# A change to a kernel

A Trainium2 kernel in raw Bass. Each change is traced through the code before it is run; then its result is given, and at the end why.

## The inputs

From the reference program:

~~~python
D_MODEL = 1024
BATCH = 1
SEQ = 512
DEPTH = 1
GRID_W = 64
NA_WIDTH = D_MODEL // 2
NA_HEADS = 8
NA_HEAD_DIM = NA_WIDTH // NA_HEADS
WIN_ROWS_MAX = 8
WIN_COLS = 16
POOL_WIDTH = D_MODEL - NA_WIDTH
POOL_WINDOWS = (2, 4, 8, 16)
POOL_GROUPS = len(POOL_WINDOWS)
POOL_GROUP_DIM = POOL_WIDTH // POOL_GROUPS
MIX_WIDTH = NA_WIDTH + POOL_WIDTH
IN_WIDTH = 3 * NA_WIDTH + POOL_WIDTH
D_FF = -(-8 * D_MODEL // (3 * 256)) * 256
EPS = 1e-6
HEAD_DIM = 64
N_HEADS = 8
N_KV_HEADS = 2
GROUP = N_HEADS // N_KV_HEADS
WINDOW = 128
BLOCK = 128
ATTN_SCALE = HEAD_DIM ** -0.5
ATTN_WIDTH = N_HEADS * HEAD_DIM
KV_WIDTH = N_KV_HEADS * HEAD_DIM
CONV_GROUPS = 8
CONV_WIDTH = CONV_GROUPS * 64
CONV_K = 3
IN_WIDTH_2 = ATTN_WIDTH + 2 * KV_WIDTH + 3 * CONV_WIDTH + 2 * D_MODEL
D_FF_2 = 2816
FFN_CONV_K = 3
NORM_EPS = 1e-5
_drawn_inputs = setup_inputs
def setup_inputs(seed=0):
    out = dict(first_inputs(seed))
    for name, value in second_inputs(seed + 1).items():
        if name != "x":
            out[name + "_2"] = value
    return out
def setup_inputs(seed=0):
    import zlib
    import numpy as np
    out = dict(_drawn_inputs(seed))
    spreads = {}
    factors = {'norm1_g': 3.579,
     'q_norm_g': 8.0,
     'k_norm_g': 8.0,
     'rpb': 5.164,
     'pool_scale': 4.05,
     'norm2_g': 3.542,
     'mix_norm_2': 3.828,
     'b_in_2': 3.375,
     'sinks_2': 64.0,
     'ffn_norm_2': 23.24,
     'final_norm_2': 7.721}
    for name, (base, spread) in spreads.items():
        noise = np.random.default_rng([zlib.crc32(name.encode()), seed]).standard_normal(out[name].shape)
        drawn = base * np.exp(spread * noise) if base else spread * noise
        out[name] = __import__('jax').numpy.asarray(drawn.astype(out[name].dtype))
    for name, factor in factors.items():
        out[name] = (out[name] * factor).astype(out[name].dtype)
    return out
~~~

## The kernel

This version passes the check below. Parts that the changes do not touch are left out, as marked.

~~~python
from contextlib import ExitStack
import concourse.bass as bass
from concourse import mybir
ALU = mybir.AluOpType
ACT = mybir.ActivationFunctionType
F32 = mybir.dt.float32
F32R = mybir.dt.float32r
AX_X = mybir.AxisListType.X
P = 128
MASKED = -1e30
def two_blocks(
    nc, x, norm1_g, w_in, q_norm_g, k_norm_g, rpb, w_pool, pool_scale, w_out, norm2_g, w_gate, w_up,
    w_down, mix_norm_2, w_in_2, b_in_2, sinks_2, conv_w_2, w_attn_branch_2, w_conv_branch_2,
    w_out_2, ffn_norm_2, w_up_2, ffn_conv_w_2, w_down_2, final_norm_2, out,
):
    T, D = x.shape[1], x.shape[2]
    KC = D // P
    NT = T // P
    F = w_gate.shape[2]
    FC = F // P
    assert (T, D, F, w_up_2.shape[2]) == (512, 1024, 2816, 2 * F)
    HALF = KC * P
    GROUPS = [(g, min(KC, FC - g)) for g in range(0, FC, KC)]
    HEADS, HD = 8, 64
    GRID = 64
    ROWS = T // GRID
    RB, CB = rpb.shape[2], rpb.shape[3]
    UNITS = 16
# ... lines 29 to 31 left out
    FFN_PANELS = FC + len(GROUPS) * D // 256
    IN2 = FFN1 + FFN_PANELS
    MIX2 = IN2 + 9
    OUT2 = MIX2 + 2 * KC
    FFN2 = OUT2 + D // 256
    PANELS = FFN2 + FFN_PANELS
    with ExitStack() as ctx:
        def sb(name, shape, dt=F32):
            return ctx.enter_context(nc.sbuf_tensor(name, shape, dt))
        def sem(name):
            return ctx.enter_context(nc.semaphore(name))
        ps = ctx.enter_context(nc.psum_tensor("ps", [P, 8, 512], F32))
# ... lines 44 to 73 left out
        mid = sb("mid", [P, 14400])
        vec_of = {}
        vec_loads = []
        V_ROWS = [0, 0, 0]
        def vector_rows(name, tile, src):
            vec_of[name] = sum(V_ROWS[:tile]) + V_ROWS[tile]
            vec_loads.append((tile, V_ROWS[tile], src))
            V_ROWS[tile] += src.shape[0]
# ... lines 82 to 88 left out
        Q_ROW = V_ROWS[0]
        V_ROWS[0] += 2
        taps = ffn_conv_w_2[0].rearrange("t (r c) -> t r c", c=P)
        FR = 2 * FC
# ... lines 93 to 95 left out
        NV = sum(V_ROWS)
        vec = sb("vec", [P, NV])
        def col(name, i=0):
            return vec[:, bass.ds(vec_of[name] + i, 1)]
# ... lines 100 to 106 left out
        PAD = 8
        U = T + 2 * PAD
# ... lines 109 to 112 left out
        BR = 256
# ... lines 114 to 123 left out
        CZ = T + 4
# ... lines 125 to 127 left out
        merged = mid[:, 0:4096]
        branch = mid[:, 4096:5120].rearrange("p (b s) -> p b s", b=2)
        gates = mid[:, 5120:6144].rearrange("p (b s) -> p b s", b=2)
# ... lines 131 to 144 left out
        mm_done = sem("mm_done")
        evacuated = sem("evacuated")
# ... lines 147 to 197 left out
        gate_done = sem("gate_done")
        mix_step = sem("mix_step")
# ... lines 200 to 213 left out
        def chunk(t, k):
            return t[:, bass.ds(k * T, T)]
        def low_of(t):
            return t.bitcast(F32)
        def bank(n, m):
            return ps[:, (2 * (n % 2) if n >= 0 else 6) + m, :]
        def static(n):
            return isinstance(n, int)
        def ffn_plan(base):
            plan, n = [], base
            for f0, nf in GROUPS:
                plan.append((n, n + nf, f0, nf))
                n += nf + D // 256
            return plan
        SPAN = UNITS + 3
        def beside(first, count, units):
            steps = [(n, m, k) for n in range(first, first + count) for m in range(2)
                     for k in range(0, KC, 2)]
            cut = [len(steps) * u // units for u in range(units + 1)]
            return [steps[a:b] for a, b in zip(cut, cut[1:])] + [[] for _ in range(SPAN - units)]
# ... lines 234 to 238 left out
        SUMS_AT = {0: (0, (0,)), 4: (1, (0,)), 5: (1, (1,)), 8: (2, (0,)), 9: (2, (1,)), 10: (2, (2,)),
                   12: (3, (0,)), 13: (3, (1,)), 14: (3, (2,)), 15: (3, (3,))}
        MEANS_AT, POOL_AT = {2: 0, 6: 1, 11: 2, 16: 3}, {4: 0, 8: 1, 13: 2, 18: 3}
        AFTER = 2
        BESIDE2 = beside(IN2 + 4, 5, SPAN) + [[] for _ in range(AFTER)]
        IN2_ORDER = (0, 1, 2, 3, 5, 7, 6, 8, 4)
        CONV_PART = {IN2 + 3: (0, 0), IN2 + 4: (1, 0), IN2 + 5: (2, 0),
                     IN2 + 6: (1, 1), IN2 + 7: (2, 1), IN2 + 8: (0, 1)}
        def ends(part):
            return [u for u, steps in enumerate(BESIDE2) for n, m, k in steps
                    if CONV_PART[n][0] == part and k == KC - 2]
        CX_END, CB_END = ends(2), [0, 0] + ends(0)
        CONV_AT = [(x + 1, x + 2, max(x + 3, y + 1), max(x + 3, y + 1) + 1) for x, y in zip(CX_END, CB_END)]
        def probs(p, u):
            return p[:, u % 4, :] if u % 4 < 2 else sq[:, u % 4 - 2, :]
        def unit1(u):
            return 2 * (u // 4) + u % 2, ((3, 0), (1, 2))[u // 2 % 2]
        def keys1(b):
            return (b - 1, b) if b else (0, 3)
        def unit2(u):
            return 2 * (u // 4) + u % 2, ((0, 1), (2, 3))[u // 2 % 2]
        assert (PANELS - 1) % 2 == 0
        Y_BANKS = (2, 4, 6, 0)
        def inner(ap):
            return ap.rearrange("p (w x) -> p w x", x=GRID)[:, :, 8:56].rearrange("p w (b c) -> p b w c", c=16)
        def border(ap):
            return ap.rearrange("p (w e c) -> p w e c", e=8, c=8)[:, :, 0:8:7, :]
        def rows_up(ap, dim):
            dims = [list(d) for d in ap.ap]
            offset = ap.offset + (ROWS - 1) * dims[dim][0]
            dims[dim][0] = -dims[dim][0]
            return bass.AP(ap.tensor, offset, dims)
        def inner_q(ap):
            return rows_up(ap[:, P:T].rearrange("p (b c w) -> p b w c", b=3, c=16), 2)
        def border_q(ap):
            return rows_up(ap[:, 0:P].rearrange("p (e c w) -> p w e c", e=2, c=8), 1)
        def by_chunk(ap):
            return ap.rearrange("p (w j c) -> p j w c", j=4, c=16)
        def twice(ap):
            return bass.AP(ap.tensor, ap.offset, [list(ap.ap[0]), [0, 2], list(ap.ap[-1])])
        block = ctx.enter_context(nc.Block())
        @block.sync
        def _(sp):
            def load_x(e):
                c = slice(e * D // 2, (e + 1) * D // 2)
                for t in range(NT):
                    sp.dma_start(x_in[:, t, c], x[0, t * P:(t + 1) * P, c]).then_inc(x_landed[e][t], 16)
            def load(n, s, srcs, chunks=KC):
                for m, src in enumerate(srcs):
                    if static(n) and (n, m) == (0, 1):
                        load_x(1)
                    if not static(n) or n >= 2:
                        sp.wait_ge(w_lo_ready, 2 * n + m - 3)
                    sp.dma_start(
                        w_stage[:, s, m * HALF:(m + 1) * HALF].rearrange("p (k c) -> p k c", c=P)[:, 0:chunks, :],
                        src.rearrange("(k p) c -> p k c", p=P)).then_inc(w_landed[s][m], 16)
            def cols(w, c):
                return w[:, bass.ds(c, P)]
            def load_pairs(n0, panels, w, c0):
                with sp.Fori(0, panels // 2) as i:
                    for j in range(2):
                        c = c0 + i * 512 + j * 256
                        load(n0 + 2 * i + j, (n0 + j) % 2, [cols(w, c), cols(w, c + P)],
                             w.shape[0] // P)
            def load_ffn(base, w_g, w_u, up0, w_d):
                for n0, nd, f0, nf in ffn_plan(base):
                    with sp.Fori(0, nf // 2) as i:
                        for j in range(2):
                            c = i * 256 + (f0 + j) * P
                            load(n0 + 2 * i + j, (n0 + j) % 2, [cols(w_g, c), cols(w_u, c + up0)])
                    load_pairs(nd, D // 256, w_d[f0 * P:(f0 + nf) * P, :], 0)
# ... lines 310 to 312 left out
            for tile, r, src in vec_loads[1:]:
                sp.dma_start(vec_rows[r:r + src.shape[0], tile, :], src).then_inc(vec_landed, 16)
            for i, g in enumerate((q_norm_g, k_norm_g)):
                for e in range(2):
                    sp.dma_start(vec_rows[Q_ROW + i:Q_ROW + i + 1, 0, e * HD:(e + 1) * HD], g)\
                      .then_inc(vec_landed, 16)
            sp.dma_start(sink[:, :], bass.AP(sinks_2.tensor, sinks_2.offset, [[0, P], [1, HEADS]]))\
              .then_inc(vec_landed, 16)
            for n in range(2, 4):
                load(IN1 + n, n % 2, [cols(w_in[0], n * 256), cols(w_in[0], n * 256 + P)])
            sp.wait_ge(bias_cleared, 1)
            run = (ROWS - 1) * CB + 16
            for c in range(16):
                for dst, shift, first in ((bias_in, c, 7), (bias_in_edge, 0, 15 - c)):
                    sp.dma_start(dst[c * ROWS:(c + 1) * ROWS, :, shift:shift + run],
                                 bass.AP(rpb.tensor, rpb.offset + first,
                                         [[CB, ROWS], [RB * CB, HEADS], [1, run]])).then_inc(bias_landed, 16)
            sp.dma_start(w_pool_sb[:, :, :], w_pool[0].rearrange("g c d -> c g d")).then_inc(pool_w_landed, 16)
            load_pairs(IN1 + 4, 4, w_in[0], 1024)
            load_pairs(OUT1, D // 256, w_out[0], 0)
            load_ffn(FFN1, w_gate[0], w_up[0], 0, w_down[0])
            for i, p in enumerate(IN2_ORDER):
                load(IN2 + i, (IN2 + i) % 2, [cols(w_in_2[0], 256 * p), cols(w_in_2[0], 256 * p + P)])
            with sp.Fori(0, KC) as i:
                c = i * P
                load(MIX2 + 2 * i, MIX2 % 2,
                     [cols(w_attn_branch_2[0], c), cols(w_conv_branch_2[0], c)], 4)
                load(MIX2 + 2 * i + 1, (MIX2 + 1) % 2,
                     [cols(w_in_2[0], c + 2304), cols(w_in_2[0], c + 2304 + D)])
            load_pairs(OUT2, D // 256, w_out_2[0], 0)
            load_ffn(FFN2, w_up_2[0], w_up_2[0], F, w_down_2[0])
            for t in range(NT):
                sp.wait_ge(y_vec, t + 1)
                sp.wait_ge(y_act, t + 1)
                sp.dma_start(out[0, t * P:(t + 1) * P, :], y_out[:, t, :]).then_inc(out_landed, 16)
            sp.wait_ge(out_landed, 16 * NT)
        @block.gpsimd
        def _(pool):
            def select(ap, in_, base, pattern, mult, cmp=ALU.is_ge, fill=MASKED):
                return pool.affine_select(out=ap, in_=in_, compare_op=cmp, fill=fill, base=base,
                                          pattern=pattern, channel_multiplier=mult)
            def low_part(n, s):
                for m in range(2):
                    pool.wait_ge(w_hi_ready, 2 * n + m + 1)
                    c = slice(m * HALF, (m + 1) * HALF)
                    pool.tensor_tensor(w_lo[:, s, c], w_stage[:, s, c], low_of(w_hi[:, s, c]),
                                       ALU.subtract).then_inc(w_lo_ready, 1)
            pool.memset(ident[:, :], 0.0).then_inc(const_step, 1)
            pool.wait_ge(const_step, 1)
            select(ident[:, :], ident[:, :], 0, [[-1, P]], 1, ALU.not_equal, 1.0).then_inc(const_step, 1)
# ... lines 363 to 409 left out
        def _(act):
            tile, r, src = vec_loads[0]
            act.dma_start(vec_rows[r:r + src.shape[0], tile, :], src).then_inc(norm1_landed, 16)
            def wait_apart(signal, value):
                act.wait_ge(signal, value)
                act.sem_inc(waits_passed, 1)
            def high_part(n, s, m):
                act.wait_ge(w_landed[s][m], 8 * n - 8 * s + 16)
                if not static(n) or n >= 2:
                    act.wait_ge(mm_done, 2 * n + m - 3)
                c = slice(m * HALF, (m + 1) * HALF)
                act.activation(w_hi[:, s, c], w_stage[:, s, c], ACT.Copy).then_inc(w_hi_ready, 1)
            def ahead(n, s, blocks=(0, 1)):
                if not static(n) or n + 2 < PANELS:
                    for m in blocks:
                        high_part(n + 2, s, m)
            def norm_chunk(r, m, par, gain):
                act.activation(chunk(h_hi, m), chunk(xT, m), ACT.Copy, scale=col(gain, m)).then_inc(x_scaled, 1)
                if r or m >= 2:
                    wait_apart(sq_added, KC * r + m - 1)
                act.activation(sq[:, par, :], chunk(xT, m), ACT.Square).then_inc(x_squared, 1)
            def norm_root(r):
                act.wait_ge(norm_summed, r + 1)
                e = 0 if r < 2 else 1
                act.activation(rms[:, :], ps[:, 4, :], ACT.Sqrt, scale=1.0 / D,
                               bias=eps[:, e:e + 1]).then_inc(norm_rooted, 1)
# ... lines 436 to 438 left out
            for m in range(KC):
                act.wait_ge(x_ready, m + 1)
                act.activation(chunk(h_hi, m), chunk(xT, m), ACT.Copy, scale=col("norm1", m)).then_inc(x_scaled, 1)
                if m < 2:
                    high_part(0, 0, m)
# ... lines 444 to 447 left out
            def qk_squares(n):
                for c in (2 * n, 2 * n + 1):
                    act.wait_ge(evacuated, c + 1)
                    if c >= 2:
                        act.wait_ge(qk_summed, c - 1)
                    act.activation(p1[:, c % 2, :], (q1 if c < 4 else k1)[:, c % 4, :],
                                   ACT.Square).then_inc(qk_squared, 1)
            act.wait_ge(eps_ready, 1)
            def qk_roots(n):
                for c in (2 * n, 2 * n + 1):
                    act.wait_ge(qk_summed, c + 1)
                    if c >= 2:
                        act.wait_ge(qk_ready, c - 1)
                    act.activation(pt1[:, c % 2, :], ps[:, 5 + c % 2, :], ACT.Sqrt,
                                   scale=1.0 if c < 4 else 1.0 / HD,
                                   bias=eps[:, 2:3] if c < 4 else eps[:, 0:1]).then_inc(qk_rooted, 1)
# ... lines 464 to 473 left out
            def exps(u, p):
                act.wait_ge(scores_read, u + 1)
                for i in range(2):
                    q = probs(p, u)[:, i * 256:(i + 1) * 256]
                    act.activation(q, q, ACT.Exp, scale=-1.0, bias=neg_max[:, u % 2, i:i + 1],
                                   accum_out=exp_sum[:, u % 2, i:i + 1]).then_inc(exp_done, 1)
            def copy_pt(u, pt):
                act.wait_ge(probs_turned, u + 1)
                if u >= 2:
                    act.wait_ge(pv_done, u - 1)
                act.activation(pt[:, u % 2, :], ps[:, 6, :], ACT.Copy).then_inc(pt_ready, 1)
            for u in range(SPAN):
# ... lines 486 to 489 left out
                if u >= 6 and u % 4 == 2:
                    a = (u - 6) // 4
                    act.wait_ge(pv_done, 4 * a + 4)
                    act.activation(inner(chunk(g_hi, a)), inner_q(ps[:, 7, :]), ACT.Copy)
                    act.activation(border(chunk(g_hi, a)), border_q(ps[:, 7, :]), ACT.Copy).then_inc(heads_hi, 1)
                for n, m, k in BESIDE1[u]:
                    if k == KC - 2:
# ... lines 497 to 502 left out
            def update_norm(n0, r, gain):
                with act.Fori(0, 2) as i:
                    for j in range(2):
                        n = n0 + 2 * i + j
                        for e in range(2):
                            m = 4 * i + 2 * j + e
                            if gain != "final":
                                ahead(n, (n0 + j) % 2, [e])
                            wait_apart(evacuated, 2 * n + e + 1)
                            if gain == "final":
                                act.activation(chunk(yT, m), chunk(xT, m), ACT.Copy, scale=col(gain, m))\
                                   .then_inc(y_scaled, 1)
                                wait_apart(sq_added, KC * r + m - 1)
                                act.activation(sq[:, e, :], chunk(xT, m), ACT.Square).then_inc(x_squared, 1)
                            else:
                                norm_chunk(r, m, e, gain)
            def ffn(base, r, second):
                done = FC if second else 0
                for gi, (n0, nd, f0, nf) in enumerate(ffn_plan(base)):
                    if gi == 0:
                        norm_root(r)
                    with act.Fori(0, nf // 2) as i:
                        for j in range(2):
# ... lines 526 to 529 left out
                            ahead(n, (n0 + j) % 2)
                            wait_apart(evacuated, 2 * n + 1)
                            if second:
                                c = f0 + j + 2 * i
                                act.activation(gate, f_in[:, j, 2:2 + T], ACT.Copy,
                                               scale=col("fconv2", c)).then_inc(f_tap_act, 1)
                                wait_apart(evacuated, 2 * n + 2)
                                act.activation(up, f_in[:, 2 + j, 2:2 + T], ACT.Copy,
                                               scale=col("fconv2", c + FC)).then_inc(f_tap_act, 1)
                                act.wait_ge(f_tap_vec, 4 * (f - FC) + 3)
                            act.activation(gate, gate, ACT.Silu).then_inc(f_silu, 1)
                            wait_apart(f_prod, f + 1)
                            act.activation(chunk(g_hi, 2 * i + j), up, ACT.Copy).then_inc(f_hi, 1)
                    if gi < len(GROUPS) - 1:
                        with act.Fori(0, 2) as i:
# ... lines 545 to 554 left out
            def add_bias(ap, n, m, b):
                act.wait_ge(evacuated, 2 * n + m + 1)
                act.activation(ap, ap, ACT.Identity, bias=col("b_in", b)).then_inc(in2_biased, 1)
            norm_root(2)
# ... lines 559 to 564 left out
            for u in range(SPAN + AFTER):
# ... lines 566 to 569 left out
                                   bias=sink[:, unit2(u)[0]:unit2(u)[0] + 1]).then_inc(sink_done, 1)
                if 2 <= u < UNITS + 2:
                    copy_pt(g - 2, pt2)
                if u >= 6 and u % 4 == 2:
                    a = (u - 6) // 4
                    act.wait_ge(pv_done, UNITS + 4 * a + 4)
                    act.activation(chunk(g_hi, a), ps[:, 7, :], ACT.Copy).then_inc(heads_hi, 1)
                for c, at in enumerate(CONV_AT):
                    if u == at[0]:
                        act.wait_ge(cz_ready, c + 1)
                        act.activation(cy[:, c % 2, :], cz[:, c % 2, 2:2 + T], ACT.Copy,
                                       scale=col("conv", 8 + c)).then_inc(tap_act, 1)
                    elif u == at[2]:
                        act.wait_ge(conv_gated, c + 1)
                        act.activation(chunk(g_hi, 4 + c), cy[:, c % 2, :], ACT.Copy).then_inc(conv_hi, 1)
                for n, m, k in BESIDE2[u]:
                    if k == KC - 2:
                        ahead(n, n % 2, [m])
                        part, half = CONV_PART[n]
                        if part == 2:
                            add_bias(cx[:, m, :], n, m, 14 + 2 * half + m)
            def gate_pair(m):
                for e in range(2):
                    wait_apart(evacuated, 2 * MIX2 + 4 * m + 3 + e)
                    act.activation(gates[:, e, :], gates[:, e, :], ACT.Sigmoid,
                                   bias=col("b_in", 18 + KC * e + m)).then_inc(gate_done, 1)
            def merged_high(m):
                act.wait_ge(mix_step, 3 * m + 3)
                act.activation(chunk(g_hi, m), chunk(merged, m), ACT.Copy).then_inc(merged_hi, 1)
            with act.Fori(0, KC - 1) as i:
                ahead(MIX2 + 2 * i, MIX2 % 2)
                gate_pair(i)
                ahead(MIX2 + 1 + 2 * i, (MIX2 + 1) % 2)
            ahead(OUT2 - 2, OUT2 % 2)
            for m in range(KC - 1):
                merged_high(m)
            gate_pair(KC - 1)
            ahead(OUT2 - 1, (OUT2 - 1) % 2)
            merged_high(KC - 1)
            update_norm(OUT2, 3, "ffn")
            ffn(FFN2, 3, True)
            act.wait_ge(norm_summed, 5)
            act.activation(rms_col[:, :], ps[:, 0, 0:NT], ACT.Sqrt, scale=1.0 / D, bias=eps[:, 1:2])\
               .then_inc(norm_rooted, 1)
            act.wait_ge(rs_ready, 5)
            for t in range(NT):
                act.wait_ge(y_turned, t + 1)
                act.activation(y_out[:, t, 0:512], ps[:, Y_BANKS[t], :], ACT.Copy, scale=rs_col[:, t:t + 1])\
                   .then_inc(y_act, 1)
        @block.vector
        def _(dve):
            def take_in(n, m, par, out):
                dve.wait_ge(mm_done, 2 * n + m + 1)
                dve.tensor_tensor(out, bank(par, m), rs[:, :], ALU.mult).then_inc(evacuated, 1)
            def add_squares(r, m, squares):
                dve.wait_ge(x_squared, KC * r + m + 1)
                if not static(m) or m:
                    dve.wait_ge(sq_added, KC * r + m)
                dve.wait_ge(sum_cleared, r + 1)
                dve.tensor_tensor(sq_sum[:, :], sq_sum[:, :], squares, ALU.add).then_inc(sq_added, 1)
            def x_low(r, m, gain):
                dve.wait_ge(x_scaled, KC * r + m + 1)
                dve.scalar_tensor_tensor(chunk(h_lo, m), chunk(xT, m), col(gain, m),
                                         low_of(chunk(h_hi, m)), ALU.mult, ALU.subtract)\
                   .then_inc(h_ready, 1)
            def norm_low(r, m, par, gain):
                x_low(r, m, gain)
                add_squares(r, m, sq[:, par, :])
            def norm_factor(r):
                dve.wait_ge(norm_rooted, r + 1)
                dve.reciprocal(rs[:, :], rms[:, :]).then_inc(rs_ready, 1)
                dve.memset(sq_sum[:, :], 0.0).then_inc(sum_cleared, 1)
                dve.wait_ge(rs_ready, r + 1)
# ... lines 643 to 645 left out
            for m in range(KC):
                dve.wait_ge(x_turned, m + 1)
                dve.tensor_copy(chunk(xT, m), ps[:, m % 4, :]).then_inc(x_ready, 1)
                if m:
                    x_low(0, m - 1, "norm1")
# ... lines 651 to 654 left out
            dve.tensor_copy(vec[:, KC:NV], ps[:, 5, KC:NV])
            dve.tensor_scalar(neg_sink[:, :], sink[:, :], -1.0, None, ALU.mult).then_inc(vec_ready, 1)
            norm_factor(0)
            dve.wait_ge(vec_ready, 1)
            def qk_take(n):
                for m in range(2):
                    c = 2 * n + m
                    if c >= 4:
                        take_in(n, m, n, k1[:, c - 4, :])
                        continue
                    dve.wait_ge(mm_done, c + 1)
                    b = bank(n or -1, m)
                    dve.tensor_tensor(inner_q(q1[:, c, :]), inner(b), inner(rs[:, :]), ALU.mult)
                    dve.tensor_tensor(border_q(q1[:, c, :]), border(b), border(rs[:, :]),
                                      ALU.mult).then_inc(evacuated, 1)
            def qk_norm(n):
                for c in (2 * n, 2 * n + 1):
                    dve.wait_ge(qk_rooted, c + 1)
                    dve.reciprocal(pt1[:, c % 2, :], pt1[:, c % 2, :]).then_inc(qk_inverted, 1)
                    dve.wait_ge(qk_inverted, c + 1)
                    x_ = (q1 if c < 4 else k1)[:, c % 4, :]
                    dve.scalar_tensor_tensor(x_, x_, col("q" if c < 4 else "k"), pt1[:, c % 2, :],
                                             ALU.mult, ALU.mult).then_inc(qk_ready, 1)
            def v_take(n):
                for m in range(2):
                    a = 2 * (n - 4) + m
                    if a >= 2:
                        dve.wait_ge(v_turned, a - 1)
                    dve.wait_ge(mm_done, 2 * n + m + 1)
                    dve.tensor_tensor(v_t[:, m, 0:T].rearrange("p (j w c) -> p j w c", j=4, c=16),
                                      by_chunk(bank(n, m)), by_chunk(rs[:, :]), ALU.mult).then_inc(evacuated, 1)
            def v_copy(a):
                dve.wait_ge(v_turned, a + 1)
                dve.tensor_copy(v1[:, :, a * P:(a + 1) * P],
                                ps[:, 6 + a % 2, :].rearrange("p (j c) -> p j c", j=4)).then_inc(v_ready, 1)
            def normalise(u, p):
# ... lines 691 to 693 left out
                if u >= UNITS:
                    dve.wait_ge(sink_done, u - UNITS + 1)
                    dve.tensor_tensor(exp_all[:, i, :], total, exp_sink[:, i, :], ALU.add).then_inc(sum_ready, 1)
                    dve.wait_ge(sum_ready, u - UNITS + 1)
                    total = exp_all[:, i, :]
# ... lines 699 to 704 left out
            def negated_scores(u, p, tables, factor, bound):
                for i, table in enumerate(tables):
                    c = slice(i * 256, (i + 1) * 256)
                    ins = dve.tensor_tensor_reduce(
                        out=probs(p, u)[:, c], in0=ps[:, 4 + u % 2, c], in1=table, scale=-factor,
                        scalar=bound, op0=ALU.add, op1=ALU.min, accum_out=neg_max[:, u % 2, i:i + 1])
                ins.then_inc(scores_read, 1)
# ... lines 712 to 742 left out
                def ends(ap):
                    return ap.rearrange("p (b x) -> p b x", x=8)[:, 0:64:63, :]
# ... lines 745 to 752 left out
            def steps_before(g):
                return sum(4 + i for i in range(g))
# ... lines 755 to 788 left out
            def update(n, e, par, m):
                dve.wait_ge(mm_done, 2 * n + e + 1)
                dve.tensor_tensor(chunk(xT, m), chunk(xT, m), bank(par, e), ALU.add).then_inc(evacuated, 1)
            def update_norm(n0, r, gain):
                with dve.Fori(0, 2) as i:
                    for j in range(2):
                        n = n0 + 2 * i + j
                        for e in range(2):
                            update(n, e, n0 + j, 4 * i + 2 * j + e)
                        for e in range(2):
                            dve.wait_ge(evacuated, 2 * n + e + 1)
                            if gain == "final":
                                add_squares(r, 4 * i + 2 * j + e, sq[:, e, :])
                            else:
                                norm_low(r, 4 * i + 2 * j + e, e, gain)
            def ffn(base, r, second):
                done = FC if second else 0
                norm_factor(r)
                for gi, (n0, nd, f0, nf) in enumerate(ffn_plan(base)):
                    with dve.Fori(0, nf // 2) as i:
                        for j in range(2):
# ... lines 810 to 814 left out
                            if second:
                                c = f0 + j + 2 * i
                                for tap in range(2):
                                    for e in range(2):
# ... lines 819 to 821 left out
                                        else:
                                            dve.wait_ge(evacuated, 2 * n + e + 1)
                                            dve.wait_ge(f_tap_act, 2 * (f - FC) + e + 1)
                                        dve.scalar_tensor_tensor(
# ... lines 826 to 829 left out
                            else:
                                dve.wait_ge(evacuated, 2 * n + 2)
                            t = f_cv if second else f_in
                            gate, up = t[:, j, 0:T], t[:, 2 + j, 0:T]
                            dve.wait_ge(f_silu, f + 1)
                            dve.tensor_tensor(up, gate, up, ALU.mult).then_inc(f_prod, 1)
                            dve.wait_ge(f_hi, f + 1)
                            dve.tensor_tensor(chunk(g_lo, 2 * i + j), up, low_of(chunk(g_hi, 2 * i + j)),
# ... lines 838 to 862 left out
            def conv_stage(c, stage):
                m, y = c % 2, cy[:, c % 2, :]
                if stage == 0:
                    dve.wait_ge(in2_biased, 6 + c + 1)
                    dve.scalar_tensor_tensor(cz[:, m, 2:2 + T], cc[:, c, :], col("b_in", 10 + c), cx[:, m, :],
                                             ALU.add, ALU.mult).then_inc(cz_ready, 1)
                elif stage == 1:
                    dve.wait_ge(cz_ready, c + 1)
                    dve.wait_ge(tap_act, c + 1)
                    for tap in range(2):
                        if tap:
                            dve.wait_ge(tap_vec, 2 * c + 1)
                        dve.scalar_tensor_tensor(y, cz[:, m, 1 - tap:1 - tap + T], col("conv", 4 * (1 - tap) + c), y,
                                                 ALU.mult, ALU.add).then_inc(tap_vec, 1)
                elif stage == 2:
                    dve.wait_ge(tap_vec, 2 * c + 2)
                    dve.wait_ge(evacuated, 2 * (IN2 + (8 if c >= 2 else 3)) + m + 1)
                    dve.scalar_tensor_tensor(y, cb[:, c, :], col("b_in", 6 + c), y, ALU.add, ALU.mult)\
                       .then_inc(conv_gated, 1)
# ... lines 882 to 887 left out
                g = UNITS + u
                if u < UNITS:
                    h, bs = unit2(u)
                    dve.wait_ge(scores_done, g + 1)
                    dve.wait_ge(probs_turned, g - 3)
                    negated_scores(g, p2, [mask2[:, int(b > 0), :] for b in bs], HD ** -0.5,
                                   neg_sink[:, h:h + 1])
                if 1 <= u <= UNITS:
                    normalise(g - 1, p2)
                if u >= 6 and u % 4 == 2:
                    a = (u - 6) // 4
                    dve.wait_ge(heads_hi, 4 + a + 1)
                    dve.tensor_tensor(chunk(g_lo, a), ps[:, 7, :], low_of(chunk(g_hi, a)), ALU.subtract)\
                       .then_inc(heads_ready, 1)
                for c, at in enumerate(CONV_AT):
                    if u in at:
                        conv_stage(c, at.index(u))
                for n, m, k in BESIDE2[u]:
                    if k == KC - 2:
                        part, half = CONV_PART[n]
                        take_in(n, m, n, (cb[:, 2 * half + m, :], cc[:, 2 * half + m, :], cx[:, m, :])[part])
            def take_branches(m):
                n = MIX2 + 2 * m
                for e in range(2):
                    dve.wait_ge(mm_done, 2 * n + e + 1)
                    dve.tensor_copy(branch[:, e, :], bank(MIX2, e)).then_inc(evacuated, 1)
            def merge(m):
                n = MIX2 + 2 * m + 1
                for e in range(2):
                    take_in(n, e, MIX2 + 1, gates[:, e, :])
                for e in range(2):
                    dve.wait_ge(gate_done, 2 * m + e + 1)
                    dve.tensor_tensor(branch[:, e, :], branch[:, e, :], gates[:, e, :], ALU.mult).then_inc(mix_step, 1)
                dve.wait_ge(mix_step, 3 * m + 2)
                dve.tensor_tensor(chunk(merged, m), branch[:, 0, :], branch[:, 1, :], ALU.add).then_inc(mix_step, 1)
                dve.wait_ge(mix_step, 3 * m + 3)
            def merged_low(m):
                dve.wait_ge(merged_hi, m + 1)
                dve.tensor_tensor(chunk(g_lo, m), chunk(merged, m), low_of(chunk(g_hi, m)), ALU.subtract)\
                   .then_inc(merged_ready, 1)
            with dve.Fori(0, KC - 1) as i:
                take_branches(i)
                merge(i)
            take_branches(KC - 1)
            for m in range(KC - 1):
                merged_low(m)
            merge(KC - 1)
            merged_low(KC - 1)
            update_norm(OUT2, 3, "ffn")
            dve.memset(f_in[:, :, 0:2], 0.0).then_inc(pads_cleared, 1)
            dve.wait_ge(pads_cleared, 3)
            ffn(FFN2, 3, True)
            dve.wait_ge(norm_rooted, 5)
            dve.reciprocal(rs_col[:, :], rms_col[:, :]).then_inc(rs_ready, 1)
            dve.wait_ge(rs_ready, 5)
            for t in range(NT):
                dve.wait_ge(y_turned, t + 1)
                dve.tensor_scalar(y_out[:, t, 512:1024], ps[:, Y_BANKS[t] + 1, :], rs_col[:, t:t + 1], None,
                                  ALU.mult).then_inc(y_vec, 1)
        @block.tensor
        def _(pe):
            def step(par, blocks, k, operands, first, last, banks=None):
                for m in blocks:
                    x_hi, x_lo = operands(m, k)
                    w = slice(m * HALF + k * P, m * HALF + (k + 1) * P)
                    wh, wl = w_hi[:, par, w], w_lo[:, par, w]
                    for i, (a, b) in enumerate(((wh, x_hi), (wh, x_lo), (wl, x_hi))):
                        ins = pe.matmul(bank(par if banks is None else banks, m), a, b,
                                        start=first and i == 0, stop=last and i == 2)
                    if last:
                        ins.then_inc(mm_done, 1)
            def open_block(n, m):
                pe.wait_ge(w_lo_ready, 2 * n + m + 1)
                if not static(n) or n >= 2:
                    pe.wait_ge(evacuated, 2 * n + m - 3)
            def of(hi, lo):
                return lambda m, k: (hi[:, k * T:(k + 1) * T], lo[:, k * T:(k + 1) * T])
            H, G = of(h_hi, h_lo), of(g_hi, g_lo)
            def panel(n, par, operands, ready=None, base=0, order=range(KC)):
                order = list(order)
                for blocks in ([(0, 1)] if ready is not None else [(0,), (1,)]):
                    for m in blocks:
                        open_block(n, m)
                    for a, k in enumerate(order):
                        if ready is not None:
                            pe.wait_ge(ready, base + k + 1)
                        step(par % 2, blocks, k, operands, a == 0, a == len(order) - 1)
            def norm_sum(r):
                pe.wait_ge(sq_added, KC * (r + 1))
                pe.matmul(ps[:, 4, :], ones[:, :], sq_sum[:, :], start=True, stop=True).then_inc(norm_summed, 1)
# ... lines 978 to 988 left out
            def qk_sum(n):
                for c in (2 * n, 2 * n + 1):
                    pe.wait_ge(qk_squared, c + 1)
                    if c >= 2:
                        pe.wait_ge(qk_rooted, c - 1)
                    pe.matmul(ps[:, 5 + c % 2, :], head_ones[:, :], p1[:, c % 2, :], start=True, stop=True)\
                      .then_inc(qk_summed, 1)
            def turn_v(a):
                pe.wait_ge(evacuated, 2 * (4 + a // 2) + a % 2 + 1)
                if a == 0:
                    pe.wait_ge(qk_rooted, 8)
                if a >= 2:
                    pe.wait_ge(v_ready, a - 1)
                for j in range(4):
                    ins = pe.transpose(ps[:, 6 + a % 2, j * P:(j + 1) * P], v_t[:, a % 2, j * P:(j + 1) * P], ident[:, :])
                ins.then_inc(v_turned, 1)
            def block(n, m):
                open_block(n, m)
                for k in range(KC):
                    step(n % 2, [m], k, H, k == 0, k == KC - 1)
# ... lines 1009 to 1042 left out
            def turn_probs(u, p):
                pe.wait_ge(probs_ready, u + 1)
                if u:
                    pe.wait_ge(pt_ready, u)
                for j in range(4):
                    ins = pe.transpose(ps[:, 6, j * P:(j + 1) * P], probs(p, u)[:, j * P:(j + 1) * P], ident[:, :])
                ins.then_inc(probs_turned, 1)
            def score_pair(u, unit, queries, keys):
                for i in range(2):
                    for e in range(2):
                        h, bs = unit((u + e) % UNITS)
                        r = slice(HD * e, HD * e + HD)
                        b = bs[i]
                        ins = pe.matmul(ps[:, 4 + e, i * 256:(i + 1) * 256], queries(r, h, b), keys(r, h, b),
                                        start=True, stop=True)
                        if i == 1:
                            ins.then_inc(scores_done, 1)
# ... lines 1060 to 1074 left out
            def beside_unit(steps):
                for n, m, k in steps:
                    if k == 0:
                        open_block(n, m)
                    for kk in (k, k + 1):
                        step(n % 2, [m], kk, H, kk == 0, kk == KC - 1)
            def keys_of1(r, h, b):
                keys = by_chunk(k1[r, h // 2, :])
                return keys[:, b - 1:b + 1] if b else keys[:, 0:4:3]
            def pool_matmul(u):
                if u in POOL_AT:
                    g = POOL_AT[u]
                    pe.wait_ge(pool_in, g + 1)
                    pe.matmul(ps[:, g, :], w_pool_sb[:, g, :], u_pad[:, g % 2, PAD:PAD + T], start=True,
                              stop=True).then_inc(pool_mm, 1)
# ... lines 1090 to 1115 left out
            def panels(n0, pairs, operands, order=None, first=0):
                order = list(order or range(KC))
                with pe.Fori(first, pairs) as i:
                    for j in range(2):
                        panel(n0 + 2 * i + j, n0 + j, operands, order=order)
# ... lines 1121 to 1133 left out
            def ffn(base, r, done):
                for gi, (n0, nd, f0, nf) in enumerate(ffn_plan(base)):
                    if gi == 0:
                        panel(n0, n0, H, h_ready, KC * r)
                        norm_sum(r)
                        panel(n0 + 1, n0 + 1, H)
                    panels(n0, nf // 2, H, first=0 if gi else 1)
                    panel(nd, nd, G, f_ready, done + f0, range(nf))
                    panel(nd + 1, nd + 1, G, order=range(nf))
                    panels(nd, 2, G, range(nf), first=1)
# ... lines 1144 to 1155 left out
            ins.then_inc(v_turned, 1)
            pe.wait_ge(k2_ready, 1)
            def keys_of2(r, h, b):
                keys = k2[r, 0 if h // 4 == h % 2 else 1, :]
                return keys[:, (b - 1) * P:(b + 1) * P] if b else twice(keys[:, 0:P])
            for u in range(0, SPAN + 1, 2):
                g = UNITS + u
                if u < UNITS:
                    pe.wait_ge(scores_read, g)
                    score_pair(g, unit2, lambda r, h, b: q2[r, h // 2, b * P:(b + 1) * P], keys_of2)
                if u == 2:
                    pe.wait_ge(v_ready, 5)
                if u >= 4:
                    value_pair(g - 4, unit2, pt2, lambda h, j: v2[:, j, h // 4 * HD:(h // 4 + 1) * HD],
                               lambda b: (b - 1, b))
                if 2 <= u < UNITS + 2:
                    turn_probs(g - 2, p2)
                beside_unit(BESIDE2[u])
                if 2 <= u < UNITS + 2:
                    turn_probs(g - 1, p2)
                beside_unit(BESIDE2[u + 1])
            def branches(n):
                for m in range(2):
                    if static(n):
                        pe.wait_ge((heads_ready, conv_ready)[m], (8, 4)[m])
                    open_block(n, m)
                    for k in range(4):
                        step(MIX2 % 2, [m], k, lambda m, k: G(m, 4 * m + k), k == 0, k == 3)
            branches(MIX2)
            panel(MIX2 + 1, MIX2 + 1, H)
            with pe.Fori(1, KC) as i:
                branches(MIX2 + 2 * i)
                panel(MIX2 + 2 * i + 1, MIX2 + 1, H)
            panel(OUT2, OUT2, G, merged_ready)
            panel(OUT2 + 1, OUT2 + 1, G)
            panels(OUT2, 2, G, first=1)
            ffn(FFN2, 3, FC)
            def turn_y(t, k):
                return pe.transpose(ps[:, Y_BANKS[t] + k // 4, (k % 4) * P:(k % 4 + 1) * P],
                                    yT[:, k * T + t * P:k * T + (t + 1) * P], ident[:, :])
            pe.wait_ge(evacuated, 2 * PANELS - 2)
            for k in range(KC):
                pe.wait_ge(y_scaled, k + 1)
                for t in range(NT - 1):
                    ins = turn_y(t, k)
                    if k == KC - 1:
                        ins.then_inc(y_turned, 1)
            pe.wait_ge(evacuated, 2 * PANELS)
            pe.wait_ge(sq_added, 5 * KC)
            for t in range(NT):
                ins = pe.matmul(ps[:, 0, t:t + 1], sq_sum[:, t * P:(t + 1) * P], ones[:, 0:1], start=True, stop=True)
            ins.then_inc(norm_summed, 1)
            pe.wait_ge(norm_rooted, 5)
# ... lines 1209 to 1211 left out
_INS = ["x", "norm1_g", "w_in", "q_norm_g", "k_norm_g", "rpb", "w_pool", "pool_scale", "w_out", "norm2_g",
# ... lines 1213 to 1215 left out
def kernel(**inputs):
# ... lines 1217 to 1221 left out
    for name in _INS:
        a = np.ascontiguousarray(inputs[name])
        arrays["in_" + name] = a
        args.append(nc.dram_tensor("in_" + name, a.shape, mybir.dt.from_np(a.dtype), kind="ExternalInput").ap())
    shape = inputs["x"].shape
    args.append(nc.dram_tensor("out_0", shape, F32, kind="ExternalOutput").ap())
# ... lines 1228 to 1231 left out
~~~

## The check

Each version is built for the chip and then run in the instruction-level simulator with its race detector on. The run must end, and the outputs must be finite and agree with the reference within bounds. A version can fail by a data race, a semaphore race, a deadlock, NaN or inf, wrong values, a read of memory that it has not written, or a refusal by the build. The simulator fills memory that was never written with NaN and refuses most reads of bytes that still belong to an earlier tile. The race detector takes semaphore waits and drains, with what follows from them, as order. Queue order serves between TensorE's matmuls and transposes, except in the row-tile case below; on another engine it does not order a compute instruction's write after an earlier compute instruction's read, whatever the distance. It also counts as data races, when nothing orders them, two engines on one PSUM bank and 32-partition quadrant, reads included; two matmuls from different row tiles of one tiling mode into one bank and quadrant; and two Pool instructions in which different Q7 cores both read or both write the same 16 partitions, the cores being counted from each operand's start partition. A wait on an engine's compute instruction covers its earlier compute instructions. Most reads of SBUF or PSUM bytes last written under another tensor's name are refused, padding included.

## Change 1, to the kernel above

~~~diff
--- before.py
+++ after.py
@@ -333,12 +333,15 @@
             load_ffn(FFN1, w_gate[0], w_up[0], 0, w_down[0])
             for i, p in enumerate(IN2_ORDER):
                 load(IN2 + i, (IN2 + i) % 2, [cols(w_in_2[0], 256 * p), cols(w_in_2[0], 256 * p + P)])
-            with sp.Fori(0, KC) as i:
-                c = i * P
-                load(MIX2 + 2 * i, MIX2 % 2,
-                     [cols(w_attn_branch_2[0], c), cols(w_conv_branch_2[0], c)], 4)
-                load(MIX2 + 2 * i + 1, (MIX2 + 1) % 2,
-                     [cols(w_in_2[0], c + 2304), cols(w_in_2[0], c + 2304 + D)])
+            def load_branches(n, s, c):
+                load(n, s, [cols(w_attn_branch_2[0], c), cols(w_conv_branch_2[0], c)], 4)
+            def load_gates(n, s, c):
+                load(n, s, [cols(w_in_2[0], c + 2304), cols(w_in_2[0], c + 2304 + D)])
+            load_gates(MIX2, MIX2 % 2, 0)
+            load_branches(MIX2 + 1, (MIX2 + 1) % 2, 0)
+            with sp.Fori(1, KC) as i:
+                load_branches(MIX2 + 2 * i, MIX2 % 2, i * P)
+                load_gates(MIX2 + 2 * i + 1, (MIX2 + 1) % 2, i * P)
             load_pairs(OUT2, D // 256, w_out_2[0], 0)
             load_ffn(FFN2, w_up_2[0], w_up_2[0], F, w_down_2[0])
             for t in range(NT):
@@ -588,15 +591,18 @@
                         part, half = CONV_PART[n]
                         if part == 2:
                             add_bias(cx[:, m, :], n, m, 14 + 2 * half + m)
-            def gate_pair(m):
+            def gate_pair(m, behind=2):
                 for e in range(2):
-                    wait_apart(evacuated, 2 * MIX2 + 4 * m + 3 + e)
+                    wait_apart(evacuated, 2 * MIX2 + 4 * m + behind + 1 + e)
                     act.activation(gates[:, e, :], gates[:, e, :], ACT.Sigmoid,
                                    bias=col("b_in", 18 + KC * e + m)).then_inc(gate_done, 1)
             def merged_high(m):
                 act.wait_ge(mix_step, 3 * m + 3)
                 act.activation(chunk(g_hi, m), chunk(merged, m), ACT.Copy).then_inc(merged_hi, 1)
-            with act.Fori(0, KC - 1) as i:
+            ahead(MIX2, MIX2 % 2)
+            gate_pair(0, 0)
+            ahead(MIX2 + 1, (MIX2 + 1) % 2)
+            with act.Fori(1, KC - 1) as i:
                 ahead(MIX2 + 2 * i, MIX2 % 2)
                 gate_pair(i)
                 ahead(MIX2 + 1 + 2 * i, (MIX2 + 1) % 2)
@@ -906,15 +912,14 @@
                     if k == KC - 2:
                         part, half = CONV_PART[n]
                         take_in(n, m, n, (cb[:, 2 * half + m, :], cc[:, 2 * half + m, :], cx[:, m, :])[part])
-            def take_branches(m):
-                n = MIX2 + 2 * m
+            def take_branches(n, par):
                 for e in range(2):
                     dve.wait_ge(mm_done, 2 * n + e + 1)
-                    dve.tensor_copy(branch[:, e, :], bank(MIX2, e)).then_inc(evacuated, 1)
+                    dve.tensor_copy(branch[:, e, :], bank(par, e)).then_inc(evacuated, 1)
+            def take_gates(n, par):
+                for e in range(2):
+                    take_in(n, e, par, gates[:, e, :])
             def merge(m):
-                n = MIX2 + 2 * m + 1
-                for e in range(2):
-                    take_in(n, e, MIX2 + 1, gates[:, e, :])
                 for e in range(2):
                     dve.wait_ge(gate_done, 2 * m + e + 1)
                     dve.tensor_tensor(branch[:, e, :], branch[:, e, :], gates[:, e, :], ALU.mult).then_inc(mix_step, 1)
@@ -925,12 +930,22 @@
                 dve.wait_ge(merged_hi, m + 1)
                 dve.tensor_tensor(chunk(g_lo, m), chunk(merged, m), low_of(chunk(g_hi, m)), ALU.subtract)\
                    .then_inc(merged_ready, 1)
-            with dve.Fori(0, KC - 1) as i:
-                take_branches(i)
+            take_gates(MIX2, MIX2)
+            for e in range(2):
+                dve.wait_ge(gate_done, e + 1)
+                dve.wait_ge(mm_done, 2 * (MIX2 + 1) + e + 1)
+                dve.tensor_tensor(branch[:, e, :], bank(MIX2 + 1, e), gates[:, e, :], ALU.mult).then_inc(evacuated, 1)
+            dve.wait_ge(evacuated, 2 * (MIX2 + 1) + 2)
+            dve.tensor_tensor(chunk(merged, 0), branch[:, 0, :], branch[:, 1, :], ALU.add).then_inc(mix_step, 3)
+            dve.wait_ge(mix_step, 3)
+            with dve.Fori(1, KC - 1) as i:
+                take_branches(MIX2 + 2 * i, MIX2)
+                take_gates(MIX2 + 2 * i + 1, MIX2 + 1)
                 merge(i)
-            take_branches(KC - 1)
+            take_branches(OUT2 - 2, OUT2 - 2)
             for m in range(KC - 1):
                 merged_low(m)
+            take_gates(OUT2 - 1, OUT2 - 1)
             merge(KC - 1)
             merged_low(KC - 1)
             update_norm(OUT2, 3, "ffn")
@@ -1174,17 +1189,17 @@
                 if 2 <= u < UNITS + 2:
                     turn_probs(g - 1, p2)
                 beside_unit(BESIDE2[u + 1])
-            def branches(n):
+            def branches(n, par):
                 for m in range(2):
                     if static(n):
                         pe.wait_ge((heads_ready, conv_ready)[m], (8, 4)[m])
                     open_block(n, m)
                     for k in range(4):
-                        step(MIX2 % 2, [m], k, lambda m, k: G(m, 4 * m + k), k == 0, k == 3)
-            branches(MIX2)
-            panel(MIX2 + 1, MIX2 + 1, H)
+                        step(par % 2, [m], k, lambda m, k: G(m, 4 * m + k), k == 0, k == 3)
+            panel(MIX2, MIX2, H)
+            branches(MIX2 + 1, MIX2 + 1)
             with pe.Fori(1, KC) as i:
-                branches(MIX2 + 2 * i)
+                branches(MIX2 + 2 * i, MIX2)
                 panel(MIX2 + 2 * i + 1, MIX2 + 1, H)
             panel(OUT2, OUT2, G, merged_ready)
             panel(OUT2 + 1, OUT2 + 1, G)
~~~

### Trace

1. The diff, hunk by hunk.
- sync: slots MIX2 and MIX2+1 swap contents for pair 0. Gate weights go to MIX2 and the 4-chunk branch weights to MIX2+1. The loop starts at 1. Touches w_stage, w_landed.
- scalar: `gate_pair` gains `behind`. Pair 0 is peeled with `behind=0`, with `ahead(MIX2)` and `ahead(MIX2+1)` around it. Touches gates, gate_done, w_hi.
- vector: `take_branches(n, par)` and `take_gates(n, par)` become separate. Pair 0 is peeled: the products read PSUM directly and increment evacuated, and the sum increments mix_step by 3. Touches branch, gates, merged, banks 0 to 3.
- tensor: `panel(MIX2, MIX2, H)` comes first, then `branches(MIX2 + 1, MIX2 + 1)`. The loop over 1..7 is unchanged apart from `par`.

2. Does each panel still get its own weights? Panel MIX2 uses H (KC chunks) and receives the 2304 and 2304+D columns. Panel MIX2+1 uses G with k 0..3 and receives attn and conv branch weights with `chunks=4`. Pairs 1..7 load branches at MIX2+2i and gates at MIX2+2i+1, as PE consumes them. `high_part` copies the whole half, chunks 4..7 included. Those stage bytes hold an earlier full panel, so they are written memory, and the PE reads only chunks 0..3. The loads still run in order of n, with `w_lo_ready >= 2n+m-3`. Closed.

3. Counts of evacuated. Let E = 2*MIX2, all earlier blocks.
- Panel MIX2: take_gates gives E+1, E+2.
- Panel MIX2+1: the two products give E+3, E+4.
- i=1: branches E+5, E+6; gates E+7, E+8.
- i=7: branches at n=OUT2-2 give E+29, E+30; gates at OUT2-1 give E+31, E+32.
`gate_pair(0, 0)` waits for E+1, E+2. `gate_pair(1)` waits for E+4+2+1 = E+7, then E+8. `gate_pair(7)` waits for E+28+3 = E+31, E+32. All match the gate writes.

4. Counts of mix_step and gate_done. Pair 0 adds 3. `merge(1)` adds two products, giving 4 and 5, waits `3*1+2 = 5`, adds to 6, and waits 6. `merge(7)` waits 23 and reaches 24. `merged_high(0)` waits 3 and `merged_high(7)` waits 24. gate_done reaches 2 for pair 0 and 4 for pair 1, as waited. All increments of mix_step come from Vector, so no threshold can be met by a different increment.

5. Is `.then_inc(mix_step, 3)` legal on a compute instruction? The Trainium skill's overview lists compute semaphores as incrementing by 1. Its DMA page names larger completion increments only for DMA. The printed kernel uses only 1 on engine instructions. Whether the builder refuses 3 is not shown by any printed line. This remains a residual risk for a refusal, not a traced failure.

6. Pair 0 hazards on Vector. The product for e reads bank(MIX2+1, e) after mm_done 2(MIX2+1)+e+1, and reads gates[e] after gate_done e+1. It has one PSUM input and one SBUF input, which is legal, and its output is SBUF. The sum reads branch after `wait_ge(evacuated, 2*(MIX2+1)+2)`, which is E+4, the second product's completion; that covers the first. The next write of branch, in take_branches(MIX2+2), follows `wait_ge(mix_step, 3)`, which covers the sum's reads. The next write of gates, at MIX2+3, comes after the products' completion at E+4. The Scalar sigmoids were already waited through gate_done. Closed.

7. PSUM banks. Panel MIX2 opens block m after evacuated E+m-3, the evacuation of IN2+7 block m. MIX2+1 opens after E+2+m-3 = E-1+m, that of IN2+8. MIX2+2 block m needs E+4+m-3 = E+1+m, the gate take. MIX2+3 needs E+3+m, the product that read bank(MIX2+1, m). The bank pairs are 0-1 and 2-3 by parity. Attention uses banks 4 to 7, so running panel MIX2 while head copies of bank 7 are unfinished does not collide.

8. Can it deadlock? Scalar `ahead(MIX2)` prepares MIX2+2 and waits mm_done E+1 and E+2, from panel MIX2. That panel's weights come from ahead(IN2+7), earlier. `gate_pair(0,0)` waits for Vector's take_gates, which needs only that panel. `ahead(MIX2+1)` waits mm_done E+3 and E+4, from branches, which need heads_ready 8 and conv_ready 4. The Scalar work for those lies before `ahead(MIX2)`, in the u loop. For Vector, CX_END = [5,7,13,15] and CB_END = [0,0,17,18] give CONV_AT ending at (14,15,18,19) and (16,17,19,20). With SPAN+AFTER = 21 the last stage runs at u=20, before take_gates. No cycle.

9. `branches(MIX2+1, ...)` has a static n, so the heads_ready and conv_ready waits still occur once, before the first read of g_hi and g_lo. Loop trips read the same completed chunks. g_hi is overwritten by `merged_high` only after `ahead(OUT2-2)`, whose waits 2*OUT2+m-3 cover both blocks of the last branch panel. g_lo is overwritten by merged_low after `take_branches(OUT2-2, OUT2-2)` has waited for the same blocks. The parity of OUT2-2 equals that of MIX2. Closed.

10. Does gates get written too early over an older tenant of mid[5120:6144]? Formerly the gate take followed both branch blocks, hence heads_ready 8 and conv_ready 4. Now it follows only mm_done E+1.
- Tenants last read by the PE (queries, keys, values, turned probabilities) are covered, because PE issues their matmuls before panel MIX2 and matmuls complete in order.
- Probabilities read by Scalar and Vector precede the transposes through exp_done and probs_ready, so they are covered too.
- A conv tenant (cy read at u=20) would not be covered by this wait. The layout lines of mid are left out. branch block 0, at 4096:4608, was already written without any conv_ready wait, which hints that the low part of mid is attention storage but does not prove it for 5120:6144.

11. merged chunk 0 is written after both blocks of MIX2+1, hence after heads_ready 8 and conv_ready 4, as strong as before. `rs` and h_hi/h_lo stay unchanged through MIX, so panel MIX2 with H reads valid data and take_in scales it by rs. The branch product deliberately carries no rs, as the old tensor_copy did. The bias column 18+KC*e+0 is unchanged. Values agree.

12. Weighing. Every printed count, bank and buffer reuse closes. The riskiest new access is the earlier write of gates at MIX2. For attention tenants it is closed by `dve.wait_ge(mm_done, 2 * n + m + 1)` together with PE order; conv tenants rest on the unseen layout. After that comes the increment by 3. Neither leads to a failure in printed lines, so the forecast is a pass.

Verdict before the run: it passes the check (chance of passing: 77 in 100).

### Result

The version passed the check. It also gave the right result on a Trainium2 chip.

## Why change 1 passed

A near version failed with a data race:

~~~text
RaceCondition: Single-core race (core 0)
READ(mid) without proper synchronization with prior op WRITE(mid) which is DVE instruction #555, but this READ is only synchronized with DVE instructions through #553.
Prior Instruction I-4476 : DVE TensorCopy wait:S[mm_done]>=113 out=[dt.float32@mid_set+4096:[[14400, 128], [1, 512]]] in=[dt.float32@ps_set:[[4096, 128], [1, 512]]]  update:S[evacuated]++1
Current Instruction I-4480 : DVE TensorTensor wait:S[gate_done]>=1 out=[dt.float32@mid_set+4096:[[14400, 128], [1, 512]]] in=[dt.float32@mid_set+4096:[[14400, 128], [1, 512]], dt.float32@mid_set+5120:[[14400, 128], [1, 512]]] op=AluOpType.mult  update:S[mix_step]++1
~~~

From that version to this one:

~~~diff
--- before.py
+++ after.py
@@ -932,6 +932,11 @@
                    .then_inc(merged_ready, 1)
             take_gates(MIX2, MIX2)
-            take_branches(MIX2 + 1, MIX2 + 1)
-            merge(0)
+            for e in range(2):
+                dve.wait_ge(gate_done, e + 1)
+                dve.wait_ge(mm_done, 2 * (MIX2 + 1) + e + 1)
+                dve.tensor_tensor(branch[:, e, :], bank(MIX2 + 1, e), gates[:, e, :], ALU.mult).then_inc(evacuated, 1)
+            dve.wait_ge(evacuated, 2 * (MIX2 + 1) + 2)
+            dve.tensor_tensor(chunk(merged, 0), branch[:, 0, :], branch[:, 1, :], ALU.add).then_inc(mix_step, 3)
+            dve.wait_ge(mix_step, 3)
             with dve.Fori(1, KC - 1) as i:
                 take_branches(MIX2 + 2 * i, MIX2)
~~~

The weak place is the order of `branch` against the multiply in pair 0. `merge` has no wait on the branch copies. In the old order, and still in pairs 1 to 7, they come before the gate takes. So `gate_pair`'s wait on `evacuated`, passed on through `gate_done`, covers them too.

Pair 0 now takes gates first. With mm_done 113 = 2*(MIX2+1)+1, MIX2 is 55, and `gate_pair(0, 0)` waits only for evacuated 111 and 112, the two gate takes. In the near version the copy I-4476 (DVE #555) writes `mid_set+4096` afterwards. I-4480 reads it behind `gate_done>=1`, which reaches DVE #553, likely the first gate take. Vector queue order does not count; the vector-engine page likewise says that its DRAIN does not make a same-engine read-after-write safe.

The passing version removes that read: each product takes `bank(MIX2 + 1, e)` directly, behind its own `mm_done` wait. In pair 0 `branch` is then read only by the sum, after `dve.wait_ge(evacuated, 2 * (MIX2 + 1) + 2)`, which is 114, the second product's completion. The deciding rule, that the read needs a semaphore path to the write or an explicit drain between them, comes from the check's description.

The trace in hindsight. The forecast was right. Step 6 decided it: products from PSUM, then the sum behind evacuated E+4, which is 114 with E = 110. Step 12 ranked the early write of `gates` as the riskiest access, while the near version broke at the read of `branch`, which step 6 had closed. Step 10 rested on left-out layout lines of `mid` and partly on a hint; the simulator reported no race there. Step 5 left open `.then_inc(mix_step, 3)`: the build accepted it and the chip gave the right result with it, so the overview's increment of 1 for compute semaphores was no bar here.

To carry over. When a change swaps the order of two producers on one engine, recheck every consumer wait that covered the second producer's predecessor only through order; a Vector read of a Vector write needs a wait that covers the write, if only through a later Vector instruction, or an explicit drain.
